# A change to a kernel

A Trainium2 kernel in Tile for eight cores. Each change is traced through the code before it is run; then its result is given, and at the end why.

## The inputs

From the reference program:

~~~python
D_MODEL = 1024
BATCH = 1
SEQ = 256
DEPTH = 2
N_MIXERS = 4
D_FF = 2816
N_MOD = 9
EPS = 1e-6
Q_BLOCK = 128
GRID_W = 64
POOL_WINDOWS = (2, 4, 8, 16)
N_POOL = len(POOL_WINDOWS)
POOL_GROUP = D_MODEL // N_POOL
DIFF_HEADS = 8
DIFF_HEAD_DIM = D_MODEL // DIFF_HEADS // 2
DIFF_V_DIM = 2 * DIFF_HEAD_DIM
ROPE_THETA = 500000.0
ROT_DIM = DIFF_HEAD_DIM // 4
GQA_HEADS = 8
GQA_KV_HEADS = 2
GQA_HEAD_DIM = D_MODEL // GQA_HEADS
GQA_GROUP = GQA_HEADS // GQA_KV_HEADS
GQA_Q_DIM = GQA_HEADS * GQA_HEAD_DIM
GQA_KV_DIM = GQA_KV_HEADS * GQA_HEAD_DIM
AXIAL_THETA = 10000.0
AXIAL_DIM = GQA_HEAD_DIM // 2
CONV_WIDTH = 3
kernel_name = "hybrid_interleaved_adaln_encoder"
_drawn_inputs = setup_float32
def setup_float32(seed: int = 0) -> dict:
    key = jax.random.key(0)
    ks = jax.random.split(key, 24)
    def nrm(k, shape, scale):
        return jax.random.normal(k, shape, jnp.float32) * scale
    D = D_MODEL
    return {
        "x": nrm(ks[0], (BATCH, SEQ, D), 1.0),
        "c": nrm(ks[1], (BATCH, D), 1.0),
        "mod_w": nrm(ks[2], (DEPTH, D, N_MOD * D), 0.5 * D ** -0.5),
        "mod_b": nrm(ks[3], (DEPTH, N_MOD * D), 0.02),
        "norm_g": 1.0 + nrm(ks[4], (DEPTH, 3, D), 0.1),
        "ffn_w_gu": nrm(ks[5], (DEPTH, 2, D, 2 * D_FF), D ** -0.5),
        "ffn_w_down": nrm(ks[6], (DEPTH, 2, D_FF, D), D_FF ** -0.5),
        "pool_w": nrm(ks[7], (N_POOL, POOL_GROUP, POOL_GROUP), POOL_GROUP ** -0.5),
        "pool_scale": 1.0 + nrm(ks[8], (D,), 0.1),
        "diff_w_qkv": nrm(ks[9], (D, 3 * D), D ** -0.5),
        "diff_lambda": nrm(ks[10], (4, DIFF_HEAD_DIM), 0.1),
        "diff_subln_g": 1.0 + nrm(ks[11], (DIFF_V_DIM,), 0.1),
        "diff_w_o": nrm(ks[12], (D, D), D ** -0.5),
        "gqa_w_qkv": nrm(ks[13], (D, GQA_Q_DIM + 2 * GQA_KV_DIM), D ** -0.5),
        "gqa_q_norm_g": 1.0 + nrm(ks[14], (GQA_HEAD_DIM,), 0.1),
        "gqa_k_norm_g": 1.0 + nrm(ks[15], (GQA_HEAD_DIM,), 0.1),
        "gqa_w_o": nrm(ks[16], (D, D), D ** -0.5),
        "conv_w_in": nrm(ks[17], (D, 3 * D), D ** -0.5),
        "conv_w": nrm(ks[18], (CONV_WIDTH, D), CONV_WIDTH ** -0.5),
        "conv_w_out": nrm(ks[19], (D, D), D ** -0.5),
        "final_g": 1.0 + nrm(ks[20], (D,), 0.1),
    }
def setup_float32(seed=0):
    import zlib
    import numpy as np
    out = dict(_drawn_inputs(seed))
    spreads = {}
    factors = {'diff_lambda': 2.956, 'diff_subln_g': 2.836}
    for name, (base, spread) in spreads.items():
        noise = np.random.default_rng([zlib.crc32(name.encode()), seed]).standard_normal(out[name].shape)
        drawn = base * np.exp(spread * noise) if base else spread * noise
        out[name] = __import__('jax').numpy.asarray(drawn.astype(out[name].dtype))
    for name, factor in factors.items():
        out[name] = (out[name] * factor).astype(out[name].dtype)
    return out
def setup_inputs():
    return {k: jnp.asarray(v).astype(jnp.bfloat16) for k, v in setup_float32(0).items()}
~~~

## The kernel

This version passes the check below.

~~~python
import math
import ml_dtypes
import numpy as np
import concourse.bass as bass
from concourse import mybir
F32 = mybir.dt.float32
BF = mybir.dt.bfloat16
I32 = mybir.dt.int32
ACTF = mybir.ActivationFunctionType
OP = mybir.AluOpType
AX = mybir.AxisListType
CORES = ("core_a", "core_b", "hbm")
EPS = 1e-6
FF = 352
LAM_INIT = 0.8 - 0.6 * math.exp(-0.3)
def input_shard_spec():
    return {
        "c": (None, CORES),
        "mod_w": (None, CORES, None),
        "ffn_w_down": (None, None, CORES, None),
        "diff_w_o": (CORES, None),
    }
def _tables():
    ident = np.eye(128, dtype=np.float32)
    rot = np.zeros((128, 128), np.float32)
    for b in (0, 64):
        for d in range(8):
            rot[b + d, b + d + 8] = -1.0
            rot[b + d + 8, b + d] = 1.0
    cb = np.concatenate([ident, rot.T, np.full((128, 128), 1.0 / 1024, np.float32),
                         np.full((128, 128), 1.0 / 128, np.float32), np.zeros((128, 256), np.float32)], axis=1)
    left = np.float32(EPS)
    for k in range(3):
        part = np.float32(ml_dtypes.bfloat16(left))
        cb[k, 512:640] = part
        left = np.float32(left - part)
    cb[0:3, 640:768] = 1.0
    inv = 1.0 / (500000.0 ** (np.arange(0, 16, 2, dtype=np.float64) / 16))
    ang = np.arange(256)[None, :] * inv[:, None]
    cs = np.ones((128, 256), np.float32)
    sn = np.zeros((128, 256), np.float32)
    for b in (0, 64):
        for h in (0, 8):
            cs[b + h:b + h + 8] = np.cos(ang)
            sn[b + h:b + h + 8] = np.sin(ang)
    rope = np.concatenate([cs, sn], axis=1)
    pool = np.zeros((8, 2, 96), np.float32)
    for r in range(8):
        for s in range(2):
            t = 128 * s + 16 * r + np.arange(16)
            for g, w in enumerate((2, 4, 8, 16)):
                cnt = np.clip(t + w // 2, 0, 256) - np.clip(t - w // 2, 0, 256)
                pool[r, s, g * 16:(g + 1) * 16] = 1.0 / cnt
            tw = 128 * s + 16 * r - 8 + np.arange(32)
            pool[r, s, 64:96] = (tw >= 0) & (tw < 256)
    pool = np.repeat(pool.reshape(8, 1, 192), 128, axis=1).reshape(1024, 192)
    return cb.astype(ml_dtypes.bfloat16), rope, np.ascontiguousarray(pool)
def kernel(tc, ins, outs):
    E = mybir.EngineType
    with tc.manual_schedule(engines={E.PE, E.DVE, E.Activation, E.Pool, E.SP}):
        _body(tc, ins, outs)
def _body(tc, ins, outs):
    nc = tc.nc
    v, sc, pe, gp = nc.vector, nc.scalar, nc.tensor, nc.gpsimd
    G = [list(range(8))]
    cb_np, rope_np, pool_np = _tables()
    cb_d = nc.inline_tensor(cb_np, name="cb_tab")
    rope_d = nc.inline_tensor(rope_np, name="rope_tab")
    pool_d = nc.inline_tensor(pool_np, name="pool_tab")
    with (
        tc.sbuf_pool(name="wt", bufs=1) as W,
        tc.sbuf_pool(name="wk", bufs=2) as K,
        tc.psum_pool(name="ps", bufs=3) as PS,
    ):
        def wt(shape, dt, name, tag=None):
            return W.tile(shape, dt, name=name, tag=tag or name)
        def ps_gu(shape=(128, 512), dt=F32):
            return PS.tile(list(shape), dt, name="gu", tag="gu", bufs=5)
        ps_y = ps_gu
        def ps_r(shape=(128, 512), dt=F32):
            return PS.tile(list(shape), dt, name="rd", tag="rd", bufs=1)
        x_sb = wt([128, 2, 1024], BF, "x_sb", "wg11")
        xn = wt([128, 2, 1024], BF, "xn", "wu11")
        xTp = wt([128, 8, 272], BF, "xTp", "wd11")
        h0 = wt([128, 8, 272], BF, "h0", "wqkv")
        c_sb = wt([128, 1], BF, "c_sb")
        lamb = wt([128, 256], BF, "lamb")
        cb = wt([128, 768], BF, "cb")
        tr1 = wt([128, 128], BF, "tr1")
        tr2 = wt([128, 128], BF, "tr2")
        poolt = wt([128, 192], F32, "poolt")
        subg = wt([128, 1], BF, "subg")
        MP = ((0, 16), (16, 8), (24, 24), (48, 24))
        modw = [[None] * 4, [None] * 4]
        wg = [[None, None], [None, None]]
        wu = [[None, None], [None, None]]
        wd = [[None, None], [None, None]]
        late = {}
        def q_mod(l, i):
            b, n = MP[i]
            modw[l][i] = t = wt([128, n * 128], BF, f"modw{l}{i}", f"modw{i}")
            h = n * 64 if n > 16 else n * 128
            for k in range(0, n * 128, h):
                yield h * 128 * 2 / 3.3e5, t[:, k:k + h], ins["mod_w"][l][:, b * 128 + k:b * 128 + k + h]
        def q_gu(l, j, which):
            src = ins["ffn_w_gu"][l][j].rearrange("(c p) f -> p c f", p=128)
            t = (wg, wu)[which]
            t[l][j] = wt([128, 8, FF], BF, f"w{which}{l}{j}", f"w{'gu'[which]}{l}{j}")
            for k, e in ((0, 4), (4, 8)) if (l, j, which) != (0, 0, 1) else ((0, 4), (4, 6), (6, 8)):
                yield 0.275 * (e - k), t[l][j][:, k:e, :], src[:, k:e, bass.ds(pid_s * FF + 2816 * which, FF)]
        def q_d(l, j):
            src = ins["ffn_w_down"][l][j]
            t = wd[l][j] = wt([128, 3, 1024], BF, f"wd{l}{j}")
            yield 1.56, t[:, 0:2, :], src[0:256, :].rearrange("(a p) d -> p a d", p=128)
            yield 0.6, t[0:96, 2, :], src[256:352, :]
        def q_small():
            yield 0.1, tr2[0:72, :], ins["mod_b"][1].rearrange("(b p) -> b p", p=128)
            yield 0.05, tr2[72:80, :], ins["pool_scale"].rearrange("(c p) -> c p", p=128)
            yield 0.05, tr2[80:88, :], ins["final_g"].rearrange("(c p) -> c p", p=128)
            yield 0.3, poolt[:], pool_d[bass.ds(pid_s * 128, 128), :]
            yield 0.2, lamb[:], ins["diff_lambda"].rearrange("a d -> (a d)").partition_broadcast(128)
            yield 0.1, subg[:], ins["diff_subln_g"].rearrange("(p a) -> p a", a=1)
        def q_pool():
            late["pw"] = t = wt([128, 8, 256], BF, "pw")
            yield 1.6, t[:], ins["pool_w"].rearrange("g (k p) e -> p (g k) e", p=128)
        def q_qkv():
            qsrc = ins["diff_w_qkv"].rearrange("(c p) f -> p c f", p=128)
            late["wqkv"] = t = wt([128, 8, 3, 128], BF, "wqkv")
            for i in range(3):
                yield 1.46, t[:, :, i, :], qsrc[:, :, bass.ds(pid_s * 128 + 1024 * i, 128)]
        def q_att():
            late["rope"] = t = wt([128, 512], F32, "rope")
            yield 0.8, t[:], rope_d[:, :]
            late["wo"] = t = wt([128, 1024], BF, "wo")
            yield 0.8, t[:], ins["diff_w_o"][:, :]
        def stream(*gens):
            for key, g in gens:
                for item in g:
                    yield key, item
                done.add(key)
        done = set()
        held = []
        def pull(gen, budget=1e9, until=None, gate=None):
            strict = isinstance(budget, tuple)
            if strict:
                budget = budget[0]
            while budget > 0 and (until is None or until not in done):
                got = held.pop() if held else next(gen, None)
                if got is None:
                    break
                if strict and got[1][0] > budget:
                    held.append(got)
                    break
                if until is not None and until in done:
                    held.append(got)
                    break
                _, (cost, o, i) = got
                ld = nc.sync.dma_start(out=o, in_=i)
                budget -= cost
                if gate is not None:
                    tc.add_manual_dep(ld.ins, gate.ins.name,
                                      mybir.DependencyInfo(mybir.DependencyClass.Sync, mybir.DependencyReason.DATA),
                                      reason="the send goes first")
        junk = wt([128, 2], F32, "junk")
        gp.memset(junk[:], 0.0)
        nc.sync.dma_start(out=x_sb[:, 0, :], in_=ins["x"][0][0:128, :])
        sc.dma_start(out=c_sb[:], in_=ins["c"].rearrange("a p -> p a"))
        nc.sync.dma_start(out=x_sb[:, 1, :], in_=ins["x"][0][128:256, :])
        sc.activation(out=junk[:], in_=junk[:], func=ACTF.Silu)
        pull(stream((None, q_mod(0, 0))))
        nc.sync.dma_start(out=cb[:], in_=cb_d[:, :])
        nc.sync.dma_start(out=tr1[0:72, :], in_=ins["mod_b"][0].rearrange("(b p) -> b p", p=128))
        nc.sync.dma_start(out=tr1[72:120, :], in_=ins["norm_g"].rearrange("l n (c p) -> (l n c) p", p=128))
        pid_s = nc.sync.partition_id()
        pid_v = nc.vector.partition_id()
        wu00 = q_gu(0, 0, 1)
        pull(stream(("wu00", wu00)), 1.5)
        rest = stream(("wu00", wu00), ("gu00", q_gu(0, 0, 0)), ("m01", q_mod(0, 1)), ("wd00", q_d(0, 0)), ("m02", q_mod(0, 2)),
                      ("small", q_small()),
                      ("m03", q_mod(0, 3)), ("pw", q_pool()), ("gu01", q_gu(0, 1, 1)), ("gu01", q_gu(0, 1, 0)),
                      ("wd01", q_d(0, 1)), ("m11", q_mod(1, 0)), ("m11", q_mod(1, 1)), ("m11", q_mod(1, 2)),
                      ("gu10", q_gu(1, 0, 1)), ("gu10", q_gu(1, 0, 0)), ("wd10", q_d(1, 0)),
                      ("qkv", q_qkv()), ("att", q_att()), ("m12", q_mod(1, 3)), ("gu11", q_gu(1, 1, 0)), ("gu11", q_gu(1, 1, 1)),
                      ("wd11", q_d(1, 1)), ("end", iter(())))
        ident = cb[:, 0:128]
        rotT = cb[:, 128:256]
        ones_d = cb[:, 256:384]
        ones_e = cb[:, 384:512]
        eps3 = cb[0:3, 512:640]
        one3 = cb[0:3, 640:768]
        m_in = [[wt([128, n], F32, f"m_in{i}") for i, (_, n) in enumerate(MP)]]
        m_out = [[wt([128, 8, n], F32, f"m_out{i}") for i, (_, n) in enumerate(MP)]]
        m_in1 = wt([128, 48], F32, "m_inL")
        m_out1 = wt([128, 8, 48], F32, "m_outL")
        m_in.append([None, None, None, wt([128, 24], F32, "m_inL2")])
        m_out.append([None, None, None, wt([128, 8, 24], F32, "m_outL2")])
        rs_w = [32, 16, 16, 16, 16]
        rs_out = [[wt([128, 8, 8, rs_w[i]], BF, f"rs{i}{s}") for s in range(2)] for i in range(5)]
        ag_out = [[wt([128, 8, 8, 16], BF, f"ag{i}{s}") for s in range(2)] for i in range(4)]
        fin_out = [[wt([128, 512], BF, f"fo{s}{h}") for h in range(2)] for s in range(2)]
        shared = [t[:] for a in fin_out + rs_out + ag_out + m_out + [[m_out1]] for t in a if t is not None]
        nsem = len(shared)
        with tc.collective(replica_groups=G, shared_outs=shared, sems=nsem) as cc:
            sems = list(cc.sems)
            def send(out, src, last, budget=0.0, until=None, **kw):
                s = sems.pop(0)
                inc = cc.remote_dma_broadcast_einops(out, src, remote_sem=s, **kw)
                pull(rest, budget, until, gate=last)
                cc.wait_inc(s, inc, acquire=[out])
            def gather(out, src, last, budget=0.0):
                send(out, src, last, repeat="R p c w -> S p R c w", budget=budget)
            def scatter(out, src, last, budget=4.6):
                send(out, src, last, rearrange="R p S c w -> S p R c w", budget=budget)
            def need(key):
                pull(rest, until=key)
            def rsqrt(out, m, between=None):
                w = m.shape[-1]
                n = m.shape[0]
                a = K.tile([n, w], F32, name="na_", tag=f"na{n}_{w}")
                v.tensor_scalar(out=out.bitcast(I32), in0=m.bitcast(I32), scalar1=-0.5, scalar2=1594953887.0,
                                op0=OP.mult, op1=OP.add)
                v.tensor_tensor(out=a[:], in0=out, in1=out, op=OP.mult)
                v.tensor_tensor(out=a[:], in0=a[:], in1=m, op=OP.mult)
                if between is not None:
                    between()
                v.scalar_tensor_tensor(out=a[:], in0=a[:], scalar=-2.25330509, in1=a[:], op0=OP.add, op1=OP.mult)
                v.scalar_tensor_tensor(out=out, in0=a[:], scalar=2.28251872, in1=out, op0=OP.add, op1=OP.mult)
            zt = wt([128, 512], BF, "zt")
            v.memset(zt[:], 0.0)
            cact = wt([128, 1], BF, "cact")
            sc.activation(out=cact[:], in_=c_sb[:], func=ACTF.Silu)
            def mod_all(l, parts, m_in, m_out, bank=ps_r, **kw):
                p = bank()
                n = 0
                for i in parts:
                    for b in range(MP[i][1]):
                        pe.matmul(p[:, n:n + 1], lhsT=modw[l][i][:, b * 128:(b + 1) * 128],
                                  rhs=cact[:], start=True, stop=True)
                        n += 1
                last = sc.activation(out=m_in[:], in_=p[:, 0:n], func=ACTF.Copy)
                send(m_out[:], m_in[:], last, repeat="R p b -> S p R b", **kw)
            def mod_part(l, i, **kw):
                mod_all(l, (i,), m_in[l][i], m_out[l][i], **kw)
            mod = [wt([128, 72], F32, f"mod{l}") for l in range(2)]
            def mod_done(l, i, e=None):
                e = e or v
                b0, n = MP[i] if l == 0 or i == 3 else (0, 48)
                mo = m_out[l][i] if l == 0 or i == 3 else m_out1
                if e is v:
                    v.tensor_reduce(out=mod[l][:, b0:b0 + n], in_=mo[:].rearrange("p r b -> p b r"),
                                    axis=AX.X, op=OP.add)
                else:
                    h = K.tile([128, 4, n], F32, name="mh", tag=f"mh{n}", bufs=1)
                    e.tensor_tensor(out=h[:], in0=mo[:, 0:4, :], in1=mo[:, 4:8, :], op=OP.add)
                    e.tensor_tensor(out=h[:, 0:2, :], in0=h[:, 0:2, :], in1=h[:, 2:4, :], op=OP.add)
                    e.tensor_tensor(out=mod[l][:, b0:b0 + n], in0=h[:, 0, :], in1=h[:, 1, :], op=OP.add)
                src = pt[l][:, b0:b0 + n]
                e.tensor_tensor(out=mod[l][:, b0:b0 + n], in0=mod[l][:, b0:b0 + n], in1=src, op=OP.add)
                todo = ((((make_A, 0),), ((make_G, 0),), ((make_G, 1), (make_A, 1)), ((make_A, 2), (make_G, 2))),
                        (((make_A, 0), (make_G, 0), (make_A, 1)), None, None, ((make_G, 1), (make_A, 2), (make_G, 2))))
                for f, k in todo[l][i]:
                    f(l, k, e)
            v.memset(xTp[:, :, 0:8], 0.0)
            v.memset(xTp[:, :, 264:272], 0.0)
            v.memset(h0[:, :, 0:8], 0.0)
            v.memset(h0[:, :, 264:272], 0.0)
            ss = wt([128, 2], F32, "ss")
            rst = wt([128, 2], F32, "rst")
            sh = wt([128, 2, 2], F32, "sh")
            for a in range(2):
                sc.activation(out=xn[:, a, 0:512], in_=x_sb[:, a, 0:512], func=ACTF.Square, accum_out=sh[:, 0, a:a + 1])
                v.scalar_tensor_tensor(out=xn[:, a, 512:1024], in0=x_sb[:, a, 512:1024], scalar=1.0,
                                       in1=x_sb[:, a, 512:1024], op0=OP.mult, op1=OP.mult,
                                       accum_out=sh[:, 1, a:a + 1])
            v.tensor_tensor(out=ss[:], in0=sh[:, 0, :], in1=sh[:, 1, :], op=OP.add)
            v.tensor_scalar(out=ss[:], in0=ss[:], scalar1=1.0 / 1024, scalar2=EPS, op0=OP.mult, op1=OP.add)
            rsqrt(rst[:], ss[:])
            for a in range(2):
                v.tensor_scalar(out=xn[:, a, :], in0=x_sb[:, a, :], scalar1=rst[:, a:a + 1], scalar2=None, op0=OP.mult)
            def warm(n, w=512):
                p = ps_gu()
                for _ in range(n):
                    pe.matmul(p[:, 0:w], lhsT=zt[:, 0:128], rhs=zt[:, 0:w], start=True, stop=True)
            def fill(n):
                p = ps_r()
                for _ in range(n):
                    pe.matmul(p[:, 0:512], lhsT=zt[:, 0:128], rhs=zt[:], start=True, stop=True)
            warm(8)
            mod_part(0, 0, budget=1e9, until="wd00")
            warm(4)
            pt = [wt([128, n], F32, f"pt{n}") for n in (120, 88)]
            def tabs(t, i, n):
                p = ps_r((128, 1024), BF)
                pe.transpose(p[:, 0:n], t[0:n, :], ident[0:n, 0:n])
                sc.activation(out=pt[i][:], in_=p[:, 0:n], func=ACTF.Copy)
            tabs(tr1, 0, 120)
            xnp = [ps_y((128, 4, 256), BF) for _ in range(2)]
            for a in range(2):
                for c in range(8):
                    pe.transpose(xnp[c // 4][:, c % 4, a * 128:(a + 1) * 128], xn[:, a, c * 128:(c + 1) * 128], ident)
            gT = [[pt[0][:, 72 + (l * 3 + n) * 8:72 + (l * 3 + n) * 8 + 8] for n in range(3)] for l in range(2)]
            pscale = pt[1][:, 72:80]
            fing = pt[1][:, 80:88]
            def blk(l, j):
                return mod[l][:, 8 * j:8 * j + 8]
            A = [[wt([128, 8], F32, f"A{l}{n}") for n in range(3)] for l in range(2)]
            B = [[blk(l, 3 * n) for n in range(3)] for l in range(2)]
            Gt = [[wt([128, 8], F32, f"G{l}{n}") for n in range(3)] for l in range(2)]
            def make_A(l, n, e):
                sc1 = blk(l, 3 * n + 1)
                if e is v:
                    v.scalar_tensor_tensor(out=A[l][n][:], in0=sc1, scalar=1.0, in1=gT[l][n], op0=OP.add, op1=OP.mult)
                else:
                    e.tensor_tensor(out=A[l][n][:], in0=sc1, in1=gT[l][n], op=OP.mult)
                    e.tensor_tensor(out=A[l][n][:], in0=A[l][n][:], in1=gT[l][n], op=OP.add)
            def make_G(l, n, e):
                g = blk(l, 3 * n + 2)
                if n == 1 and l == 0:
                    e.tensor_tensor(out=Gt[l][n][:], in0=g, in1=pscale, op=OP.mult)
                else:
                    e.tensor_scalar(out=Gt[l][n][:], in0=g, scalar1=0.5 if n != 1 else 1.0, scalar2=None, op0=OP.mult)
            xtp = [ps_y((128, 8, 128), BF) for _ in range(2)]
            for a in range(2):
                for c in range(8):
                    pe.transpose(xtp[a][:, c, :], x_sb[:, a, c * 128:(c + 1) * 128], ident)
            fill(3)
            mod_done(0, 0)
            def affine(eng, out, in_, a, b):
                if eng is sc:
                    sc.activation(out=out, in_=in_, func=ACTF.Identity, scale=a, bias=b)
                else:
                    v.tensor_scalar(out=out, in0=in_, scalar1=a, scalar2=b, op0=OP.mult, op1=OP.add)
            for lo, hi in ((0, 136), (136, 256)):
                for c in (0, 4, 1, 5, 2, 6, 3, 7):
                    affine((sc, v)[c // 4], h0[:, c, 8 + lo:8 + hi], xnp[c // 4][:, c % 4, lo:hi],
                           A[0][0][:, c:c + 1], B[0][0][:, c:c + 1])
            for a in range(2):
                v.tensor_copy(out=xTp[:, :, 8 + 128 * a:136 + 128 * a], in_=xtp[a][:])
            xw = [wt([128, 8, 32], BF, f"xw{s}") for s in range(2)]
            for s in range(2):
                v.tensor_copy(out=xw[s][:], in_=xTp[:, :, bass.ds(pid_v * 16 + 128 * s, 32)])
            def ffn_gen(hch, n, l, j, ns, i_rs, s, budget=4.6, acts=(0, 2), ahead=0, order=tuple(range(8)), ufirst=False):
                need(f"gu{l}{j}")
                hid = K.tile([128, 3, n], BF, name="hid", tag=f"hid{n}")
                need(f"wd{l}{j}")
                w = 32 if n == 144 else 16
                ys = K.tile([128, 8, 8, w], BF, name="ys", tag="ys")
                ps = {}
                def part(cp, fs, hs=(0, 1)):
                    if cp not in ps:
                        ps[cp] = ps_y()
                    for h in hs:
                        c = 2 * cp + h
                        for f in fs:
                            m = 96 if f == 2 else 128
                            pe.matmul(ps[cp][:, h * n:(h + 1) * n], lhsT=wd[l][j][0:m, f, c * 128:(c + 1) * 128],
                                      rhs=hid[0:m, f, :], start=f == 0, stop=f == 2, skip_group_check=True)
                def proj(p, k, f):
                    m = 96 if f == 2 else 128
                    for c in order:
                        pe.matmul(p[0:m, k * n:(k + 1) * n], lhsT=(wg, wu)[k][l][j][:, c, f * 128:f * 128 + m],
                                  rhs=hch(c), start=c == order[0], stop=c == order[7])
                banks = []
                if ufirst:
                    for f in range(3):
                        banks.append(ps_gu())
                        proj(banks[f], 1, f)
                        yield
                for f in range(3):
                    m = 96 if f == 2 else 128
                    p = banks[f] if ufirst else ps_gu()
                    ex = K.tile([128, n], F32, name="ex", tag="ex", bufs=3)
                    if not ufirst:
                        proj(p, 1, f)
                        yield
                    proj(p, 0, f)
                    sc.activation(out=ex[0:m, :], in_=p[0:m, 0:n], func=ACTF.Silu)
                    if f == 2:
                        for cp in range(ahead):
                            part(cp, (0, 1), (0,))
                    yield
                    v.tensor_tensor(out=hid[0:m, f, :], in0=ex[0:m, :], in1=p[0:m, n:2 * n], op=OP.mult)
                    yield
                for cp in range(4):
                    part(cp, (2,) if cp < ahead else (0, 1, 2), (0,))
                    part(cp, (0, 1, 2), (1,))
                    last = evac(cp in acts, ys, ps[cp], n, cp, Gt[l][ns], w)
                    if cp == 3:
                        scatter(rs_out[i_rs][s][:], ys[:], last, budget)
                    yield
            def evac(act, ys, p, n, cp, gate, w):
                src = p[:, 0:2 * n]
                if act:
                    for h in range(2):
                        c = 2 * cp + h
                        view = bass.AP(src.tensor, src.offset + h * n, [list(src.ap[0]), [16, 8], [1, w]])
                        last = sc.activation(out=ys[:, :, c, :], in_=view, func=ACTF.Copy, scale=gate[:, c:c + 1])
                    return last
                view = bass.AP(src.tensor, src.offset, [list(src.ap[0]), [16, 8], [n, 2], [1, w]])
                g = gate[:, 2 * cp:2 * cp + 2].unsqueeze(1).unsqueeze(3).to_broadcast([128, 8, 2, w])
                return v.tensor_tensor(out=ys[:, :, 2 * cp:2 * cp + 2, :], in0=view, in1=g, op=OP.mult)
            def reduce_psum(rs, w, extra=None, bank=ps_r):
                p = bank((128, 8, w))
                if extra is not None:
                    pe.matmul(p[:], lhsT=ident, rhs=extra, start=True, stop=False)
                for r in range(8):
                    pe.matmul(p[:], lhsT=ident, rhs=rs[:, r, :, :], start=r == 0 and extra is None, stop=r == 7)
                return p
            xps = [PS.tile([128, 8, 16], F32, name=f"xps{s}", tag=f"xps{s}", bufs=1) for s in range(2)]
            def seed(s, x):
                xh = K.tile([128, 8, 16], BF, name="xh", tag="xh")
                xl = K.tile([128, 8, 16], BF, name="xl", tag="xl")
                v.tensor_copy(out=xh[:], in_=x)
                v.tensor_tensor(out=xl[:], in0=x, in1=xh[:], op=OP.subtract)
                yield
                pe.matmul(xps[s][:], lhsT=ident, rhs=xh[:], start=True, stop=False)
                pe.matmul(xps[s][:], lhsT=ident, rhs=xl[:], start=False, stop=True)
            def reduce_add(rs, s):
                for r in range(8):
                    pe.matmul(xps[s][:], lhsT=ident, rhs=rs[:, r, :, :], start=False, stop=r == 7,
                              skip_group_check=True)
                return xps[s]
            def bc_c(t, w):
                return t.unsqueeze(2).to_broadcast([128, 8, w])
            hook = [None, None]
            def norm(x, w, a, b, out, sq_act=False):
                sq = K.tile([128, 8, w], BF, name="sq", tag=f"sq{w}")
                if sq_act:
                    sc.activation(out=sq[:], in_=x, func=ACTF.Square)
                else:
                    v.tensor_tensor(out=sq[:], in0=x, in1=x, op=OP.mult)
                xa = K.tile([128, 8, w], F32, name="xa", tag=f"xa{w}")
                v.tensor_tensor(out=xa[:], in0=x, in1=bc_c(a, w), op=OP.mult)
                yield
                p = ps_r((128, w))
                pe.matmul(p[:], lhsT=eps3, rhs=one3[:, 0:w], start=True, stop=False)
                for c in range(8):
                    pe.matmul(p[:], lhsT=ones_d, rhs=sq[:, c, :], start=False, stop=c == 7)
                r = K.tile([128, w], F32, name="rs", tag=f"rs{w}")
                rsqrt(r[:], p[:], lambda: hook[0] and hook[0]())
                yield
                rb = r[:].unsqueeze(1).to_broadcast([128, 8, w])
                if b is None:
                    return v.tensor_tensor(out=out, in0=xa[:], in1=rb, op=OP.mult)
                v.tensor_tensor(out=xa[:], in0=xa[:], in1=rb, op=OP.mult)
                if hook[1] is not None:
                    hook[1]()
                return v.tensor_tensor(out=out, in0=xa[:], in1=b, op=OP.add)
            def norm_gather(x, l, n, i, s, sq_act=False):
                h = K.tile([128, 8, 16], BF, name="hs", tag="hs", bufs=4)
                last = yield from norm(x, 16, A[l][n][:], bc_c(B[l][n], 16), h[:], sq_act)
                gather(ag_out[i][s][:], h[:], last, {(0, 0): 6.6, (2, 1): 1e9}.get((i, s), 0.0))
            def chain(i_rs, s, l, n, i):
                x = reduce_add(rs_out[i_rs][s], s)
                yield from norm_gather(x[:], l, n, i, s, True)
            def final_chain(s):
                x = reduce_add(rs_out[4][s], s)
                sq = K.tile([128, 8, 16], BF, name="sq", tag="sq16")
                sc.activation(out=sq[:], in_=x[:], func=ACTF.Square)
                h = K.tile([128, 8, 16], BF, name="hs", tag="hs", bufs=4)
                v.tensor_tensor(out=h[:], in0=x[:], in1=bc_c(fing, 16), op=OP.mult)
                yield
                pm = ps_r((16, 1))
                pe.matmul(pm[:], lhsT=one3[:, 0:16], rhs=eps3[:, 0:1], start=True, stop=False)
                for c in range(8):
                    pe.matmul(pm[:], lhsT=sq[:, c, :], rhs=ones_d[:, 0:1], start=False, stop=c == 7)
                p0, p1 = ps_gu((16, 4, 128), BF), ps_gu((16, 4, 128), BF)
                for c in range(8):
                    pe.transpose((p0, p1)[c // 4][:, c % 4, :], h[:, c, :], ident)
                r = K.tile([16, 1], F32, name="fr", tag="fr")
                sc.activation(out=r[:], in_=pm[:], func=ACTF.Sqrt)
                v.reciprocal(out=r[:], in_=r[:])
                yield
                ft = K.tile([16, 8, 128], BF, name="ft", tag="ys")
                f0, f1 = ft[:, 0:4, :], ft[:, 4:8, :]
                l1 = v.tensor_scalar(out=f1, in0=p1[:], scalar1=r[:], scalar2=None, op0=OP.mult)
                l0 = sc.activation(out=f0, in_=p0[:], func=ACTF.Copy, scale=r[:])
                for h, t, last in ((1, f1, l1), (0, f0, l0)):
                    send(fin_out[s][h][:], t.rearrange("p c d -> p (c d)"), last, repeat="R p f -> S (R p) f")
                for h in (1, 0):
                    (sc, nc.sync)[h].dma_start(out=outs[0][0][128 * s:128 * s + 128, 512 * h:512 * h + 512], in_=fin_out[s][h][:])
            pinv = [poolt[:, 96 * s:96 * s + 64].rearrange("p (g t) -> p g t", g=4) for s in range(2)]
            pmask = [poolt[:, 96 * s + 64:96 * s + 96] for s in range(2)]
            def pool_chain(s):
                pw = late["pw"]
                bm = wt([128, 8, 32], F32, f"bm{s}")
                v.tensor_tensor(out=bm[:], in0=bc_c(B[0][1], 32),
                                in1=pmask[s].unsqueeze(1).to_broadcast([128, 8, 32]), op=OP.mult)
                yield
                x1 = reduce_psum(rs_out[0][s], 32, xw[s][:], ps_gu)
                h = K.tile([128, 8, 32], F32, name="hw", tag="hw")
                xk = K.tile([128, 8, 16], F32, name="xk", tag="xk")
                g = norm(x1[:], 32, A[0][1][:], bm[:], h[:], sq_act=True)
                next(g)
                sc.activation(out=xk[:], in_=x1[:, :, 8:24], func=ACTF.Copy)
                yield
                yield from g
                yield
                t2 = K.tile([128, 8, 32], F32, name="t2", tag="t2")
                t4 = K.tile([128, 6, 32], F32, name="t4", tag="t4")
                t8 = K.tile([128, 4, 32], F32, name="t8", tag="t8")
                t16 = K.tile([128, 2, 16], F32, name="t16", tag="t16")
                v.tensor_tensor(out=t2[:, :, 1:32], in0=h[:, :, 0:31], in1=h[:, :, 1:32], op=OP.add)
                v.tensor_tensor(out=t4[:, :, 2:31], in0=t2[:, 2:8, 1:30], in1=t2[:, 2:8, 3:32], op=OP.add)
                yield
                v.tensor_tensor(out=t8[:, :, 4:29], in0=t4[:, 2:6, 2:27], in1=t4[:, 2:6, 6:31], op=OP.add)
                v.tensor_tensor(out=t16[:], in0=t8[:, 2:4, 4:20], in1=t8[:, 2:4, 12:28], op=OP.add)
                d = K.tile([128, 8, 16], F32, name="pd", tag="pd")
                parts = (t2[:, 0:2, 8:24], t4[:, 0:2, 8:24], t8[:, 0:2, 8:24], t16[:])
                for g in range(4):
                    v.tensor_tensor(out=d[:, 2 * g:2 * g + 2, :], in0=parts[g],
                                    in1=pinv[s][:, g, :].unsqueeze(1).to_broadcast([128, 2, 16]), op=OP.mult)
                db = K.tile([128, 8, 16], BF, name="pdb", tag="pdb")
                v.tensor_tensor(out=db[:], in0=d[:], in1=h[:, :, 8:24], op=OP.subtract)
                yield
                p = ps_gu((128, 8, 16))
                for g in range(4):
                    for e in range(2):
                        for k in range(2):
                            pe.matmul(p[:, 2 * g + e, :], lhsT=pw[:, 2 * g + k, e * 128:(e + 1) * 128],
                                      rhs=db[:, 2 * g + k, :], start=k == 0, stop=k == 1)
                x2 = K.tile([128, 8, 16], F32, name="x2", tag="x2")
                v.tensor_tensor(out=x2[:], in0=p[:], in1=bc_c(Gt[0][1][:], 16), op=OP.mult)
                v.tensor_tensor(out=x2[:], in0=x2[:], in1=xk[:], op=OP.add)
                yield from norm_gather(x2[:], 0, 2, 0, s)
                yield
                yield from seed(s, x2[:])
            def hcols(i, s):
                return lambda c: ag_out[i][s][:, :, c, :]
            def run(*order):
                for g in order:
                    if isinstance(g, int):
                        (fill if g > 0 else warm)(abs(g))
                    else:
                        next(g, None)
            def pair(f, ch, mid=None, done=None):
                run(f, f, f, f)
                if done is not None:
                    done()
                run(ch, f)
                hook[0] = lambda: run(f)
                run(ch)
                hook[0] = None
                run(f, f)
                later = mid() if mid is not None else None
                hook[1] = lambda: run(f)
                run(ch)
                hook[1] = None
                if later is not None:
                    later()
                for g in (ch, f):
                    for _ in g:
                        pass
                fill(2)
            fa = ffn_gen(lambda c: h0[:, c, 0:144], 144, 0, 0, 0, 0, 0, 0.0, order=(4, 5, 0, 6, 1, 7, 2, 3), ufirst=True)
            run(*[fa] * 3)
            mod_part(0, 1, budget=1e9, until="small")
            run(*[fa] * 4)
            mod_done(0, 1)
            run(*[fa] * 6)
            fb = ffn_gen(lambda c: h0[:, c, 128:272], 144, 0, 0, 0, 0, 1, 0.0, acts=(0, 1, 2, 3))
            run(*[fb] * 3)
            mod_part(0, 2, budget=5.5)
            tabs(tr2, 1, 88)
            run(*[fb] * 3)
            need("pw")
            pa, pb = pool_chain(0), pool_chain(1)
            mod_done(0, 2)
            run(pa, pa, fb, pa, fb, fb)
            need("m03")
            mod_part(0, 3, budget=2.0)
            run(*[fb] * 4)
            mod_done(0, 3, gp)
            run(2, pa, pa, pa, pa, pb, pa, -2, pa, pb, pb, pb)
            fa = ffn_gen(hcols(0, 0), 128, 0, 1, 2, 1, 0, 0.0, acts=(0, 1, 2))
            run(fa, fa, fa, pb, fa, fa, fa, fa, fa, fa, pb, fa, fa, pb, fa, fa, pb, pb, -2)
            need("m11")
            mod_all(1, (0, 1, 2), m_in1, m_out1, bank=ps_gu, budget=(6.0,))
            run(-3, pa, pa, pb, pb)
            mod_done(1, 0, gp)
            pair(ffn_gen(hcols(0, 1), 128, 0, 1, 2, 1, 1, (4.3,), ahead=4), chain(1, 0, 1, 0, 1))
            pair(ffn_gen(hcols(1, 0), 128, 1, 0, 0, 2, 0, (4.3,), ahead=4), chain(1, 1, 1, 0, 1))
            lprod = K.tile([128, 2, 64], F32, name="lprod")
            lsum = K.tile([128, 2], F32, name="lsum")
            lexp = K.tile([128, 2], F32, name="lexp")
            nlam = wt([128, 1], F32, "nlam")
            lv = lamb[:].rearrange("p (a b d) -> p a b d", a=2, b=2)
            v.tensor_tensor(out=lprod[:], in0=lv[:, :, 0, :], in1=lv[:, :, 1, :], op=OP.mult)
            v.tensor_reduce(out=lsum[:], in_=lprod[:], axis=AX.X, op=OP.add)
            qz = [wt([128, 2, 128], BF, f"qz{s}") for s in range(2)]
            kz = wt([128, 256], BF, "kz")
            vz = [wt([128, 128], BF, f"vz{s}") for s in range(2)]
            gsub = wt([128, 1], F32, "gsub")
            v.tensor_scalar(out=gsub[:], in0=subg[:], scalar1=1.0 - LAM_INIT, scalar2=None, op0=OP.mult)
            for s in range(2):
                v.memset(qz[s][:], 0.0)
            pair(ffn_gen(hcols(1, 1), 128, 1, 0, 0, 2, 1, (2.6,), ahead=4), chain(2, 0, 1, 1, 2))
            need("att")
            wqkv, rope, wo = late["wqkv"], late["rope"], late["wo"]
            wos = wt([128, 1024], BF, "wos", "wo_s")
            sc.activation(out=lexp[:], in_=lsum[:], func=ACTF.Exp)
            def qkv(s):
                hc = hcols(2, s)
                cs = rope[:, s * 128:s * 128 + 128]
                sn = rope[:, 256 + s * 128:256 + s * 128 + 128]
                def proj(i):
                    p = ps_gu()
                    for c in range(8):
                        pe.matmul(p[:, 0:128], lhsT=wqkv[:, c, i, :], rhs=hc(c), start=c == 0, stop=c == 7)
                    return p
                def rot(src):
                    p = ps_gu((128, 128))
                    pe.matmul(p[:], lhsT=rotT, rhs=src[:], start=True, stop=True)
                    return p
                def tmp(i):
                    return K.tile([128, 128], F32, name=f"qt{i}", tag=f"qt{i}", bufs=4)
                pk = proj(1)
                kk = K.tile([128, 128], BF, name="qk", tag="qk1")
                v.tensor_copy(out=kk[:], in_=pk[:, 0:128])
                pq = proj(0)
                qq = K.tile([128, 128], BF, name="qk", tag="qk0")
                sc.activation(out=qq[:], in_=pq[:, 0:128], func=ACTF.Copy, scale=0.125)
                pr = rot(kk)
                t1, t2 = tmp(1), tmp(2)
                v.tensor_tensor(out=t1[:], in0=kk[:], in1=cs, op=OP.mult)
                v.tensor_tensor(out=t2[:], in0=pr[:], in1=sn, op=OP.mult)
                v.tensor_tensor(out=kz[:, s * 128:s * 128 + 128], in0=t1[:], in1=t2[:], op=OP.add)
                yield
                pv = proj(2)
                vt = K.tile([128, 128], BF, name="vt", tag="vt")
                sc.activation(out=vt[:], in_=pv[:, 0:128], func=ACTF.Copy)
                yield
                pr = rot(qq)
                t1, t2 = tmp(1), tmp(2)
                v.tensor_tensor(out=t1[:], in0=qq[:], in1=cs, op=OP.mult)
                v.tensor_tensor(out=t2[:], in0=pr[:], in1=sn, op=OP.mult)
                yield
                for h in range(2):
                    q = slice(64 * h, 64 * h + 64)
                    v.tensor_tensor(out=qz[s][q, h, :], in0=t1[q, :], in1=t2[q, :], op=OP.add)
                yield
                pvt = ps_y((128, 128), BF)
                pe.transpose(pvt[:], vt[:], ident)
                sc.activation(out=vz[s][:], in_=pvt[:], func=ACTF.Copy)
            def attend(s):
                p = [ps_gu((128, 256)) for _ in range(2)]
                for h in range(2):
                    pe.matmul(p[h][:], lhsT=qz[s][:, h, :], rhs=kz[:], start=True, stop=True)
                yield
                nm = [K.tile([128, 1], F32, name="nm", tag=f"nm{h}") for h in range(2)]
                for h in range(2):
                    v.tensor_reduce(out=nm[h][:], in_=p[h][:], axis=AX.X, op=OP.max, negate=True)
                yield
                P = [K.tile([128, 256], BF, name="P", tag=f"P{h}") for h in range(2)]
                sm = [K.tile([128, 1], F32, name="sm", tag=f"sm{h}") for h in range(2)]
                for h in range(2):
                    sc.activation(out=P[h][:], in_=p[h][:], func=ACTF.Exp, bias=nm[h][:], accum_out=sm[h][:])
                yield
                dg = [K.tile([128, 128], BF, name="dg", tag=f"dg{h}") for h in range(2)]
                for h in range(2):
                    rc = K.tile([128, 1], F32, name="rc", tag=f"rc{h}")
                    v.reciprocal(out=rc[:], in_=sm[h][:])
                    if h == 0:
                        v.tensor_scalar(out=dg[0][:], in0=ident, scalar1=rc[:], scalar2=None, op0=OP.mult)
                    else:
                        v.tensor_scalar(out=dg[1][:], in0=ident, scalar1=rc[:], scalar2=nlam[:], op0=OP.mult, op1=OP.mult)
                yield
                pa = ps_gu((128, 2, 128))
                for k in range(2):
                    for h in range(2):
                        pe.matmul(pa[:, k, :], lhsT=P[h][:, k * 128:(k + 1) * 128], rhs=dg[h][:], start=h == 0, stop=h == 1)
                aT = K.tile([128, 2, 128], BF, name="aT", tag="aT")
                v.tensor_copy(out=aT[:], in_=pa[:])
                yield
                po = ps_gu((128, 128))
                for k in range(2):
                    pe.matmul(po[:], lhsT=aT[:, k, :], rhs=vz[k][:], start=k == 0, stop=k == 1)
                oq = K.tile([128, 128], F32, name="oq", tag="oq")
                so = K.tile([128, 1], F32, name="so", tag="so")
                sc.activation(out=oq[:], in_=po[:], func=ACTF.Square, accum_out=so[:])
                yield
                ro = K.tile([128, 1], F32, name="ro", tag="ro")
                v.tensor_scalar(out=so[:], in0=so[:], scalar1=1.0 / 128, scalar2=EPS, op0=OP.mult, op1=OP.add)
                rsqrt(ro[:], so[:], lambda: hook[0] and hook[0]())
                on = K.tile([128, 128], BF, name="on", tag="on")
                v.tensor_scalar(out=on[:], in0=po[:], scalar1=ro[:], scalar2=None, op0=OP.mult)
                yield
                pt_ = ps_r((128, 128), BF)
                pe.transpose(pt_[:], on[:], ident)
                onT = K.tile([128, 128], BF, name="onT", tag="onT")
                sc.activation(out=onT[:], in_=pt_[:], func=ACTF.Copy)
                yield
                y = K.tile([128, 8, 8, 16], BF, name="ys", tag="ys")
                for cp in (1, 0, 3, 2):
                    p = (ps_y, ps_gu)[cp % 2]()
                    for h in range(2):
                        c = 2 * cp + h
                        pe.matmul(p[:, h * 128:(h + 1) * 128], lhsT=wos[:, c * 128:(c + 1) * 128], rhs=onT[:], start=True, stop=True)
                    last = evac(cp in (0, 2), y, p, 128, cp, Gt[1][1], 16)
                scatter(rs_out[3][s][:], y[:], last, 0.0)
            qa = qkv(0)
            cb2 = chain(2, 1, 1, 1, 2)
            run(qa, cb2, qa)
            run(cb2, cb2, qa, qa, qa)
            need("m12")
            mod_part(1, 3)
            run(cb2)
            v.tensor_scalar(out=wos[:], in0=wo[:], scalar1=gsub[:], scalar2=None, op0=OP.mult)
            v.tensor_tensor(out=nlam[:], in0=lexp[:, 1:2], in1=lexp[:, 0:1], op=OP.subtract)
            v.tensor_scalar(out=nlam[:], in0=nlam[:], scalar1=-LAM_INIT, scalar2=None, op0=OP.add)
            mod_done(1, 3, gp)
            warm(5)
            qb = qkv(1)
            run(qb, qb, qb)
            aa, ab = attend(0), attend(1)
            run(aa, 3, aa, qb, aa, ab, qb, 3, aa, ab, ab, aa, 1, ab, aa, 2)
            hook[0] = lambda: run(ab)
            run(aa)
            hook[0] = None
            run(1, ab, 1, aa, -1)
            run(ab)
            run(aa, -3, ab, -2, ab)
            ca = chain(3, 0, 1, 2, 3)
            cb2 = chain(3, 1, 1, 2, 3)
            run(1, ca)
            sc.activation(out=junk[:], in_=nlam[:].to_broadcast([128, 2]), func=ACTF.Silu)
            warm(1)
            run(ca, ca, ca)
            warm(1)
            run(cb2)
            warm(1)
            run(cb2, cb2, cb2)
            fa = ffn_gen(hcols(3, 0), 128, 1, 1, 2, 4, 0, 0.0)
            warm(3)
            for _ in fa:
                pass
            fb = ffn_gen(hcols(3, 1), 128, 1, 1, 2, 4, 1, 0.0)
            fin = final_chain(0)
            run(*[fb] * 9)
            sc.activation(out=junk[:], in_=junk[:], func=ACTF.Sqrt, scale=0.0)
            run(fb, fb, fb, fb, fb, fin, fin, fin, fin)
            for _ in final_chain(1):
                pass
~~~

## The check

Each version is built for the chip and then run in the instruction-level simulator with its race detector on. The run must end, and the outputs must be finite and agree with the reference within bounds. A version can fail by a data race, a semaphore race, a deadlock, NaN or inf, wrong values, a read of memory that it has not written, or a refusal by the build. The simulator fills memory that was never written with NaN and refuses most reads of bytes that still belong to an earlier tile. Tile gives a tile its slot at its first write; tiles of one tag take their slots in the order in which the code first writes them, while other ready work may be reordered; a deadlock over slots is found when the kernel is built.

## Change 1, to the kernel above

~~~diff
--- before.py
+++ after.py
@@ -177,10 +177,10 @@
         pull(stream(("wu00", wu00)), 1.5)
         rest = stream(("wu00", wu00), ("gu00", q_gu(0, 0, 0)), ("m01", q_mod(0, 1)), ("wd00", q_d(0, 0)), ("m02", q_mod(0, 2)),
                       ("small", q_small()),
-                      ("m03", q_mod(0, 3)), ("pw", q_pool()), ("gu01", q_gu(0, 1, 1)), ("gu01", q_gu(0, 1, 0)),
-                      ("wd01", q_d(0, 1)), ("m11", q_mod(1, 0)), ("m11", q_mod(1, 1)), ("m11", q_mod(1, 2)),
-                      ("gu10", q_gu(1, 0, 1)), ("gu10", q_gu(1, 0, 0)), ("wd10", q_d(1, 0)),
-                      ("qkv", q_qkv()), ("att", q_att()), ("m12", q_mod(1, 3)), ("gu11", q_gu(1, 1, 0)), ("gu11", q_gu(1, 1, 1)),
+                      ("m03", q_mod(0, 3)), ("pw", q_pool()), ("gu01a", q_gu(0, 1, 1)), ("gu01", q_gu(0, 1, 0)),
+                      ("wd01", q_d(0, 1)), ("m11a", q_mod(1, 0)), ("m11b", q_mod(1, 1)), ("m11", q_mod(1, 2)),
+                      ("gu10a", q_gu(1, 0, 1)), ("gu10", q_gu(1, 0, 0)), ("wd10", q_d(1, 0)),
+                      ("qkv", q_qkv()), ("att", q_att()), ("m12", q_mod(1, 3)), ("gu11a", q_gu(1, 1, 0)), ("gu11", q_gu(1, 1, 1)),
                       ("wd11", q_d(1, 1)), ("end", iter(())))
         ident = cb[:, 0:128]
         rotT = cb[:, 128:256]
@@ -560,7 +560,7 @@
             run(*[fa] * 6)
             fb = ffn_gen(lambda c: h0[:, c, 128:272], 144, 0, 0, 0, 0, 1, 0.0, acts=(0, 1, 2, 3))
             run(*[fb] * 3)
-            mod_part(0, 2, budget=5.5)
+            mod_part(0, 2, budget=(5.2,))
             tabs(tr2, 1, 88)
             run(*[fb] * 3)
             need("pw")
@@ -571,13 +571,13 @@
             mod_part(0, 3, budget=2.0)
             run(*[fb] * 4)
             mod_done(0, 3, gp)
-            run(2, pa, pa, pa, pa, pb, pa, -2, pa, pb, pb, pb)
+            run(2, pa, pa, pa, pa, -3, pa, -3, pa, pb, pb, -2, pb, -1, pb)
             fa = ffn_gen(hcols(0, 0), 128, 0, 1, 2, 1, 0, 0.0, acts=(0, 1, 2))
             run(fa, fa, fa, pb, fa, fa, fa, fa, fa, fa, pb, fa, fa, pb, fa, fa, pb, pb, -2)
             need("m11")
             mod_all(1, (0, 1, 2), m_in1, m_out1, bank=ps_gu, budget=(6.0,))
             run(-3, pa, pa, pb, pb)
-            mod_done(1, 0, gp)
+            mod_done(1, 0)
             pair(ffn_gen(hcols(0, 1), 128, 0, 1, 2, 1, 1, (4.3,), ahead=4), chain(1, 0, 1, 0, 1))
             pair(ffn_gen(hcols(1, 0), 128, 1, 0, 0, 2, 0, (4.3,), ahead=4), chain(1, 1, 1, 0, 1))
             lprod = K.tile([128, 2, 64], F32, name="lprod")
~~~

### Trace

1. Hunks, in order.
 - `rest`: five keys are renamed, so that the first or earlier generators of a group become `gu01a`, `m11a`, `m11b`, `gu10a`, `gu11a`. The generators and their order stay. This touches `done` and `need` only.
 - `mod_part(0, 2, budget=5.5)` becomes `budget=(5.2,)`, the strict form. It changes which SP loads are issued at that send.
 - The `run(2, pa, ...)` line: the first `pb` moves behind the last `pa`, and the `-2` becomes `-3, -3, -2, -1`. This adds warm matmuls into PSUM tag `gu`.
 - `mod_done(1, 0, gp)` becomes `mod_done(1, 0)`: the work on `m_out1`, `mod[1]`, `A10`, `G10` and `A11` goes from Pool to DVE, and the `mh48` tile vanishes.

2. Does every `need` still name a key that exists and covers its data? The calls are `need(f"gu{l}{j}")`, `need(f"wd{l}{j}")`, "pw", "m03", "m11", "att", "m12". `gu00`, `gu01`, `gu10`, `gu11`, `m11` all remain as the last key of their group. `stream` runs `done.add(key)` after a generator is exhausted, so `need("m11")` now returns only after all three q_mod(1, i). Before, it returned after the first. The new keys make the waits stronger.

3. Strict pull at `mod_part(0, 2)`. The earlier `until="small"` pull ended by fetching the first m03 item and putting it in `held`. The costs from there: m03 has n = 24, so h = 1536 columns, 1536*128*2/3.3e5 = 1.19 twice, sum 2.38. Then pw 1.6 gives 3.98, and the first half of `wu[0][1]` 1.1 gives 5.08. Left is 0.12. The next 1.1 exceeds it and goes to `held`. The old budget of 5.5 would have issued that item as well. Fetching the gu01a item ended q_pool, so "pw" is in `done`, and `late["pw"]` exists when `pool_chain` first reads it. "m03" is done too.

4. Next pulls. `mod_part(0, 3, budget=2.0)` pops the held half of `wu[0][1]` (1.1), then takes the first half of `wg[0][1]` (1.1) and stops at -0.2. The fb scatter has budget 0.0 and pulls nothing. `norm_gather(x2[:], 0, 2, 0, s)` for s = 0 has 6.6: second half of `wg[0][1]` 1.1, wd01 1.56 + 0.6, m11a 2048*256/3.3e5 = 1.59, m11b 0.79, first half of m11 1.19. The sum is 6.83, so the loop stops there. The second half of `modw[1][2]` is not issued yet. Formerly this send covered it.

5. Is that half missing when `mod_all(1, (0, 1, 2), ...)` reads `modw[1][2]`? `need("m11")` stands just before. "m11" is not in `done`, so the loop issues the second half, fetches the first gu10a item, sees "m11" in `done`, and appends that item to `held`. All 24 blocks are loaded under the name the matmuls read. With the old keys this line would have returned early; the rename closes it. `held` carries only one item at each moment: `held.pop()` precedes every `next`.

6. ffn (0,1) on `hcols(0, 0)`: `need("gu01")` and `need("wd01")` must hold. wd01 was drained in step 4, with m11a fetched after it, so both are done and `wg[0][1]`, `wu[0][1]` are complete. `mod_all` budget (6.0,): the held 1.1, then 1.1 + 1.1 + 1.1 + 1.56 = 5.96, then 0.6 held. From here the stream stands where the old one stood. `need("gu10")`, `need("gu11")` find complete groups after the later pulls, and the gather for (2, 1) with 1e9 empties the stream.

7. Slot reuse by the shifted loads. `modw{i}` has one slot per i, reused by l = 1. m11a, m11b and m11 are issued at the gather of step 4 or later, after `mod_part(0, 0..3)` have all written their matmuls. So each earlier tile has all readers in the program before its successor's first write. Loads that moved later are gated on `last` of a later send: first the activation of `mod_part(0, 3)`, then the final DVE add of pa's norm. Could such a gate wait for its own load? Those producers read modw03, pw and rs data, all loaded earlier on SP. No cycle. The half issued by `need("m11")` carries no gate and only follows on the queue.

8. Generator counts. `pool_chain` yields: bm 1; x1 2; rsqrt 3; after norm 4; t4 5; db 6; norm_gather 7, 8; after gather 9; seed 10; end 11. pa has run 3 before this line. New line: four pa (4 to 7), pa 8, pa 9; pb 1, 2, 3, 4. Old line: the same totals. So the gather of `ag_out[0][0]` is still written before fa reads it. Does pb 2 read `rs_out[0][1]` after its scatter? fb yields 9 + 4 = 13, and 3 + 3 + 3 + 4 = 13 nexts were given, the last of which emits the scatter. The later run gives pb five steps (5 to 9, gather included), then two each. Unchanged.

9. Warm matmuls. `warm(n)` takes a `gu` tile, 512 fp32 = one bank, five banks; `rd` has one and xps0, xps1 one each, total 8. Is any `gu` tile open across those points, so that the rotation could lock? pa 7 takes p, read by x2 in the same step; pb 2 takes x1, read by sq, xa and xk before its yield; fb has ended. No tile waits for a reader placed after the warm calls. The accumulation in xps could be damaged if a `start=True` cleared its bits, but the Trainium skill's PSUM page limits that clearing to the written bank and quadrants, and xps banks belong to other tags. Also the seeds come later. `zt` was memset.

10. pb 1 is now behind pa 9. It writes `bm1`, a single-use W tile, from `B[0][1]` and `pmask[1]`; the first reader is pb 2's norm finish at pb 4. Order kept. No K tag rotates in step 1, so rotation between pa and pb stays.

11. `mod_done(1, 0)` on DVE. `e is v` takes `tensor_reduce` of `m_out1` [128, 8, 48] viewed p b r into `mod[1][:, 0:48]`: fp32, free-axis, SBUF. The Trainium skill's Vector page forbids only partition-axis reduction. It then adds `pt[1][:, 0:48]`, written by `tabs(tr2, 1, 88)` after "small". `make_A(1,0)` reads columns 8:16, `make_G(1,0)` 16:24, `make_A(1,1)` 32:40, all under 48. `make_A` on v computes (sc + 1)*g, the same as sc*g + g. All operands start at partition 0, so the quadrant hang does not arise.

12. Could DVE now block forever on the receipt of `m_out1`? The send depends on the ACT copy of the `mod_all` matmuls, whose inputs are loads already issued, gated at latest by pa's earlier DVE op. Every needed producer stands before `mod_done(1, 0)` in DVE order. `cc.wait_inc(s, inc, acquire=[out])` precedes the read as for m_out of l = 0, and Pool has no remaining reader of `m_out1`. Readers of `A[1][0]` and `Gt[1][0]` come later in `pair`, as Tile dependencies.

13. Weighing. The riskiest new access is the `mod_all` read of `modw[1][2]`, whose second half slipped past the 6.6 pull; `need("m11")` with the renamed keys closes it. Warm slots, step counts and the DVE reduction closed as well. No fault is left standing; the forecast is a pass.

Verdict before the run: it passes the check (chance of passing: 95 in 100).

### Result

The version passed the check.

## Why change 1 passed

A near version read memory that it had not written, or went out of bounds:

~~~text
concourse.bass_interp.WorkerFailure: Worker process crashed during simulation: 1 (exit code 1), 2 (exit code 1), 3 (exit code 1), 4 (exit code 1), 5 (exit code 1), 6 (exit code 1), 7 (exit code 1), 8 (exit code 1)
Worker 1 raised RuntimeError: Attempt to read data for sbuf tensor modw12_745 (id: 119) accessed memory that's potentially conflicting with
- modw02_235 (line 76, id: 65)
~~~

From that version to this one:

~~~diff
--- before.py
+++ after.py
@@ -178,8 +178,8 @@
         rest = stream(("wu00", wu00), ("gu00", q_gu(0, 0, 0)), ("m01", q_mod(0, 1)), ("wd00", q_d(0, 0)), ("m02", q_mod(0, 2)),
                       ("small", q_small()),
-                      ("m03", q_mod(0, 3)), ("pw", q_pool()), ("gu01", q_gu(0, 1, 1)), ("gu01", q_gu(0, 1, 0)),
-                      ("wd01", q_d(0, 1)), ("m11", q_mod(1, 0)), ("m11", q_mod(1, 1)), ("m11", q_mod(1, 2)),
-                      ("gu10", q_gu(1, 0, 1)), ("gu10", q_gu(1, 0, 0)), ("wd10", q_d(1, 0)),
-                      ("qkv", q_qkv()), ("att", q_att()), ("m12", q_mod(1, 3)), ("gu11", q_gu(1, 1, 0)), ("gu11", q_gu(1, 1, 1)),
+                      ("m03", q_mod(0, 3)), ("pw", q_pool()), ("gu01a", q_gu(0, 1, 1)), ("gu01", q_gu(0, 1, 0)),
+                      ("wd01", q_d(0, 1)), ("m11a", q_mod(1, 0)), ("m11b", q_mod(1, 1)), ("m11", q_mod(1, 2)),
+                      ("gu10a", q_gu(1, 0, 1)), ("gu10", q_gu(1, 0, 0)), ("wd10", q_d(1, 0)),
+                      ("qkv", q_qkv()), ("att", q_att()), ("m12", q_mod(1, 3)), ("gu11a", q_gu(1, 1, 0)), ("gu11", q_gu(1, 1, 1)),
                       ("wd11", q_d(1, 1)), ("end", iter(())))
         ident = cb[:, 0:128]
~~~

The place closest to breaking is the read of `modw[1][2]` in `mod_all(1, (0, 1, 2), ...)`. The strict `budget=(5.2,)` holds back one half of `wu[0][1]`: 1.19 + 1.19 + 1.6 + 1.1 leaves about 0.12. `mod_part(0, 3, budget=2.0)` then takes that half and the first half of `wg[0][1]`. The 6.6 gather spends 1.1 + 1.56 + 0.6 + 1.59 + 0.79 + 1.19, about 6.83, so the second half of `modw[1][2]` is not yet issued.

Only `need("m11")` remains before the matmuls. With the renamed keys, "m11" enters `done` only when `q_mod(1, 2)` is exhausted, so the call issues the missing half.

In the near version three generators share "m11". `done.add(key)` ran when the first one ended, and `need("m11")` pulled nothing. The matmuls then read columns of the `modw2` slot that nothing had rewritten, and the message names that pair: `modw12_745` against `modw02_235`. The kernel before change 1 had the same early key. There `budget=5.5` issued one more 1.1 item, so the 6.6 gather reached 5.73 and still issued that half.

The rule comes from the code: `until` is met at the first generator that carries the key. The check's refusal of an earlier tile's bytes exposes it.

The trace in hindsight. The forecast was right. Step 5 decided it, resting on the counts of steps 3 and 4: the remaining 0.12, the 6.83 against 6.6, and the second half of `modw[1][2]` left to `need("m11")`. Step 2 had already noted that the old key let that call return after the first of three generators. The near version's message confirms this reading. The counts in steps 6, 8 and 9 (5.96, thirteen fb steps, eleven pool steps, eight banks) also recount. One clause was false: step 7 counts the rs data among what is loaded on SP, while the code fills `rs_out` by the scatters of the eight cores. Those scatters stand earlier in the code than the gated loads, so the step's conclusion that there is no cycle holds. The pass settles, for the simulator, the doubts of steps 7, 9 and 12 about slot reuse, warm tiles and the DVE wait; no chip run is shown.

To carry over. When a change alters a prefetch budget, recount which loads each later pull still covers, and check that every `need` key is marked done only by the last generator of the data it guards.
